# A change to a kernel

A Trainium2 kernel in Tile. Each change is traced through the code before it is run; then its result is given, and at the end why.

## The inputs

From the reference program:

~~~python
D_MODEL = 1024
BATCH = 1
SEQ = 512
DEPTH = 1
POOL_WINDOWS = (2, 4, 8, 16)
POOL_GROUPS = 4
POOL_GROUP_DIM = 128
POOL_WIDTH = POOL_GROUPS * POOL_GROUP_DIM
ATTN_HEADS = 8
ATTN_HEAD_DIM = 128
ATTN_WIDTH = ATTN_HEADS * ATTN_HEAD_DIM
KV_DIM = ATTN_HEAD_DIM
IDX_HEADS = 4
IDX_DIM = 64
TOPK_MAX = 256
Q_BLOCK = 128
N_BUCKETS = 32
MAX_DISTANCE = 128
N_MEM = 256
MEM_HEADS = 4
MEM_HEAD_DIM = 128
MEM_WIDTH = MEM_HEADS * MEM_HEAD_DIM
D_FF = -(-8 * D_MODEL // (3 * 256)) * 256
EPS = 1e-6
IN_SPLITS = (POOL_WIDTH, ATTN_WIDTH, KV_DIM, KV_DIM, IDX_HEADS * IDX_DIM, IDX_DIM, IDX_HEADS, D_MODEL, D_MODEL)
IN_WIDTH = sum(IN_SPLITS)
DEPTH_2 = 2
HEAD_DIM = 64
ATTN_WIDTH_2 = D_MODEL
N_Q_HEADS = ATTN_WIDTH_2 // HEAD_DIM
N_KV_HEADS = N_Q_HEADS // 4
Q_PER_KV = N_Q_HEADS // N_KV_HEADS
KV_WIDTH = N_KV_HEADS * HEAD_DIM
WINDOW = 128
ATTN_BLOCK = 128
D_INNER = D_MODEL
SSM_HEAD_DIM = 64
N_SSM_HEADS = D_INNER // SSM_HEAD_DIM
N_SSM_GROUPS = 2
D_STATE = 128
def setup_inputs(seed=0):
    out = dict(first_inputs(seed))
    for name, value in second_inputs(seed + 1).items():
        if name != "x":
            out[name + "_2"] = value
    return out
def setup_inputs(seed=0):
    import zlib
    import numpy as np
    out = dict(_drawn_inputs(seed))
    spreads = {}
    factors = {'norm_mix_post': 3.158,
     'pool_scale': 2.955,
     'norm_mem_pre': 3.69,
     'norm_mem_post': 3.562,
     'norm_ffn_pre': 3.335,
     'norm_ffn_post': 4.828,
     'conv_b_2': 7.653,
     'd_skip_2': 3.964,
     'ssm_norm_w_2': 24.552,
     'sinks_2': 4.912}
    for name, (base, spread) in spreads.items():
        noise = np.random.default_rng([zlib.crc32(name.encode()), seed]).standard_normal(out[name].shape)
        drawn = base * np.exp(spread * noise) if base else spread * noise
        out[name] = __import__('jax').numpy.asarray(drawn.astype(out[name].dtype))
    for name, factor in factors.items():
        out[name] = (out[name] * factor).astype(out[name].dtype)
    return out
~~~

## The kernel

This version passes the check below. Parts that the changes do not touch are left out, as marked.

~~~python
import math
from contextlib import ExitStack
import numpy as np
import concourse.bass as bass
from concourse import mybir
F32 = mybir.dt.float32
F32R = mybir.dt.float32r
AF = mybir.ActivationFunctionType
ALU = mybir.AluOpType
P = 128
S = 512
D = 1024
KD = D // P
NEG = -1.0e30
D_FF = 2816
KF = D_FF // P
ALPHA = 4.0 ** 0.25
TAIL = {"mix": 4, "mem": 8, "ffn": 2, "l0": 3, "l1": 3}
SLOPES = [2.0 ** (-0.5 * h) for h in range(1, 17)]
VEC = {}
def _vec_layout():
    off = 0
# ... lines 23 to 33 left out
NVEC = _vec_layout()
class Kern:
    SLOTS = {"G": 34, "R": 34, "acc": 2, "sq": 2, "ht": 2, "rs": 2}
    HALVES = (slice(0, 256), slice(256, 512))
    def __init__(self, ctx, tc, aps, taps=None):
        self.ctx, self.tc, self.nc, self.a = ctx, tc, tc.nc, aps
        self.taps = taps or {}
        pool = lambda name, **kw: ctx.enter_context(tc.tile_pool(name=name, **kw))
        self.cp = pool("const", bufs=1)
        self.wp = pool("wts", bufs=3)
        self.rp = pool("acts", bufs=1)
        self.sp = pool("small", bufs=1)
        self.pp = pool("psum", bufs=1, space=bass.MemoryType.PSUM)
        self.dp = pool("scratch", bufs=1, space=bass.MemoryType.DRAM)
        self.n = 0
    def nm(self, s):
        self.n += 1
        return f"{s}_{self.n}"
    def f(self, tag, dt=F32):
        return self.rp.tile([P, S], dt, tag=tag, bufs=self.SLOTS[tag], name=self.nm(tag))
    def r(self, tag):
        return self.f(tag, F32R)
    def s(self, tag, shape, bufs=1, dt=F32):
        return self.sp.tile(list(shape), dt, tag=tag, bufs=bufs, name=self.nm(tag))
    def ps(self, tag="mm"):
        return self.pp.tile([P, S], F32, tag=tag, bufs={"mm": 4, "lg": 2, "tr": 2}[tag], name=self.nm("ps" + tag))
    def col(self, name, j):
        off, n = VEC[name]
        return self.vec[:, off + j : off + j + 1]
    def tap(self, name, tiles):
        if name in self.taps:
            for k, t in enumerate(tiles):
                self.nc.sync.dma_start(self.taps[name][k], t)
    def weights(self, src, n=1024, pool=False):
        nc = self.nc
        raw = self.wp.tile([P, 1024], F32, tag="wraw", bufs=3, name=self.nm("wraw"))
        nc.sync.dma_start(raw[:, :n], src)
        hi = self.wp.tile([P, 1024], F32R, tag="whi", bufs=3, name=self.nm("whi"))
        lo = self.wp.tile([P, 1024], F32R, tag="wlo", bufs=2, name=self.nm("wlo"))
        nc.scalar.copy(hi[:, :n], raw[:, :n])
        eng = nc.gpsimd if pool else nc.vector
        eng.tensor_tensor(lo[:, :n], raw[:, :n], hi[:, :n].bitcast(F32), ALU.subtract)
        return hi, lo
    def split(self, src, hi, lo, scale=None):
        nc = self.nc
        if scale is None:
            nc.scalar.copy(hi, src)
            nc.vector.tensor_tensor(lo, src, hi.bitcast(F32), ALU.subtract)
        else:
            nc.scalar.activation(hi, src, AF.Copy, scale=scale)
            nc.vector.scalar_tensor_tensor(lo, src, scale, hi.bitcast(F32), ALU.mult, ALU.subtract)
    def pair(self, src, tag, scale=None, w=S):
        hi, lo = self.r(tag), self.r(tag)
        self.split(src[:, :w], hi[:, :w], lo[:, :w], scale)
        return hi, lo
    def mm3(self, out, w, xs, m=P, start=True, stop=True, woff=0):
        nc = self.nc
        whi, wlo = w
        n = len(xs)
        for k, (xh, xl) in enumerate(xs):
            c = slice(woff + k * m, woff + (k + 1) * m)
            nc.tensor.matmul(out, whi[:, c], xh, start=start and k == 0, stop=False)
            nc.tensor.matmul(out, whi[:, c], xl, start=False, stop=False)
        for k, (xh, xl) in enumerate(xs):
            c = slice(woff + k * m, woff + (k + 1) * m)
            nc.tensor.matmul(out, wlo[:, c], xh, start=False, stop=stop and k == n - 1)
    def proj(self, src, xs, n=1024, m=P, cols=slice(0, S), w=None):
        w = w or self.weights(src, n)
        pt = self.ps()
        xs = [(a[:, cols], b[:, cols]) for a, b in xs]
        o = pt[:m, : xs[0][0].shape[1]]
        self.mm3(o, w, xs, m)
        return o
    def sumsq(self, src, acc, first):
        nc = self.nc
        if first:
            self.last_sq = nc.scalar.activation(acc, src, AF.Square)
        else:
            t = self.f("sq")[:, : acc.shape[1]]
            self.last_sq = nc.scalar.activation(t, src, AF.Square)
            nc.gpsimd.tensor_tensor(acc, acc, t, ALU.add)
    def rstd(self, rs, acc, eps, scale=1.0):
        nc = self.nc
        pt = self.ps("tr")[:, : acc.shape[1]]
        nc.tensor.matmul(pt, self.ones, acc, start=True, stop=True)
        self.inv_sqrt(rs, pt, acc, eps, scale)
    def inv_sqrt(self, rs, src, u, eps, scale=1.0):
        nc = self.nc
        nc.vector.tensor_scalar(u, src, scale, eps, ALU.mult, ALU.add)
        with self.tc.issue_after(self.last_sq.ins):
            nc.scalar.preload_act_table_set("natural_log_exp_and_others")
        with self.tc.issue_after(nc.cur_bb.bb.instructions[-1]):
            nc.scalar.activation(rs, src, AF.Ln, bias=self.epst[eps], scale=scale)
        nc.scalar.activation(rs, rs, AF.Exp, scale=-0.5)
        y = self.f("sq")[:, : rs.shape[1]]
        nc.scalar.activation(y, rs, AF.Square)
        nc.vector.scalar_tensor_tensor(y, y, -0.5, u, ALU.mult, ALU.mult)
        nc.vector.scalar_tensor_tensor(rs, y, 1.5, rs, ALU.add, ALU.mult)
    def pre_norm(self, gname, h):
        nc = self.nc
        acc, rs = self.f("acc"), self.f("rs")
        def half(c):
            for k in range(KD):
                self.sumsq(self.x[k][:, c], acc[:, c], k == 0)
            self.rstd(rs[:, c], acc[:, c], 1e-6)
            for k in range(KD):
                t = self.f("ht")[:, c]
                nc.vector.scalar_tensor_tensor(t, self.x[k][:, c], self.col(gname, k), rs[:, c], ALU.mult, ALU.mult)
                self.split(t, h[k][0][:, c], h[k][1][:, c])
        return half
    def pairs(self, tag, n=KD):
        return [(self.r(tag), self.r(tag)) for _ in range(n)]
    def pre_scale(self, gname, h):
        nc = self.nc
        acc, rs = self.f("acc"), self.f("G")
        def each(k, c, x):
            g = self.col(gname, k)
            hi, lo = (t[:, c] for t in h[k])
            nc.scalar.activation(hi, x, AF.Copy, scale=g)
            nc.vector.scalar_tensor_tensor(lo, x, g, hi.bitcast(F32), ALU.mult, ALU.subtract)
            self.sumsq(x, acc[:, c], k == 0)
        return each, lambda c: self.rstd(rs[:, c], acc[:, c], 1e-6), rs
    def pump(self, n=99):
        for _ in range(n):
            if next(self.pending, None) is None:
                break
    def tail(self, load, mm, use, chain, n):
        full = slice(0, S)
        for j in range(KD - n):
            use(j, full, mm(j, load(j), full))
# ... lines 164 to 182 left out
        def use(j, c, pt):
            nc.scalar.copy(os_[j][:, c], pt)
            self.sumsq(pt, acc[:, c], j == 0)
# ... lines 186 to 199 left out
    def load_x(self):
        xs = []
        for k in range(KD):
            t = self.f("G")
            self.nc.sync.dma_start(t, self.a["xT"][k])
            xs.append(t)
        return xs
    def load(self, name, shape, eng=None):
        t = self.cp.tile(list(shape), F32, tag=name, name=name)
        (eng or self.nc.scalar).dma_start(t, self.a[name])
        return t
    def consts(self):
# ... lines 212 to 216 left out
        self.ones = self.cp.tile([P, P], F32, tag="ones", name="ones")
        nc.vector.memset(self.ones, 1.0 / D)
        self.epst = {}
        for i, v in enumerate((1e-6, 4e-6, 1e-5, 4e-5)):
            t = self.cp.tile([P, 1], F32, tag=f"eps{i}", name=f"eps{i}")
            nc.vector.memset(t, v)
            self.epst[v] = t
    def bias_tables(self):
        nc, a = self.nc, self.a
        tab = self.load("table", [32, 8])
        self.tv = self.dp.tile([8, P, 640], F32, tag="ts", name="ts")
        for c in (0, 320):
            oh = self.f("G")[:32, :320]
            nc.scalar.dma_start(oh, a["onehot"][:, c : c + 320])
            pt = self.ps("tr")
            nc.tensor.matmul(pt[:8, :320], tab, oh, start=True, stop=True)
            v = self.f("G")[:8, :320]
            nc.vector.tensor_copy(v, pt[:8, :320])
            nc.scalar.dma_start(self.tv[:, :, c : c + 320], v.unsqueeze(1).broadcast_to([8, P, 320]))
    def toeplitz(self, h):
        t = self.f("G")
        sap = self.tv[:, :, :]
        self.nc.scalar.dma_start(t, bass.AP(tensor=sap.tensor, offset=sap.offset + 127 + 640 * P * h, ap=[[639, P], [1, S]]))
        return t
    def topk_scores(self, i, qi, ki, wtok):
        nc = self.nc
        N = (i + 1) * P
# ... lines 244 to 248 left out
            pt = self.ps("lg")
# ... lines 250 to 260 left out
    def topk_mask(self, score):
        nc = self.nc
        N = score.shape[1]
# ... lines 264 to 282 left out
        return m
    def softmax_rows(self, pt, bias, pr, sink=None):
        nc = self.nc
        st = self.s("st", (P, 5), 8)
        mx, nm, sm, rc, es = (st[:, j : j + 1] for j in range(5))
# ... lines 288 to 294 left out
        nc.scalar.activation(pr, src, AF.Exp, bias=nm, accum_out=sm)
# ... lines 296 to 300 left out
    def mixer(self):
        nc, a = self.nc, self.a
        h = self.h
        W = iter(range(32))
# ... lines 305 to 323 left out
        def pool_out(g):
            pt = self.ps()
            self.mm3(pt, pwt, [pooled[g]], woff=g * P)
            t = self.f("ht")
            nc.scalar.activation(t, pt, AF.Copy, scale=self.col("pool_scale", g))
            mixed.append(self.pair(t, "R"))
        for g in range(4):
# ... lines 331 to 348 left out
            if g:
                pool_out(g - 1)
        k = self.pair(unit(), "G", scale=P ** -0.5)
        pool_out(3)
        pt = unit()
# ... lines 354 to 360 left out
        for j in range(7):
            qs.append(self.pair(unit(), "R"))
            if j % 2 and j < 7:
                masks[3 - j // 2] = self.topk_mask(sc[3 - j // 2])
        self.bias_tables()
        mrg, ga = [], []
        for j in range(8):
            pg = unit()
            t = self.f("sq")
            nc.scalar.activation(t, pg, AF.Tanh, scale=0.5)
            pa = self.proj(a["w_proj_pool"][j], mixed, 512)
            m = self.f("R")
            nc.vector.scalar_tensor_tensor(m, t, 1.0, pa, ALU.add, ALU.mult)
            mrg.append(m)
        def logits(hd):
            tb = self.toeplitz(hd)
            prs = []
            for i in range(4):
                N = (i + 1) * P
                pt = self.ps("lg")[:, :N]
                q = slice(i * P, N)
                qh, ql = qs[hd]
                for n, (l, r) in enumerate(((qh, k[0]), (qh, k[1]), (ql, k[0]))):
                    nc.tensor.matmul(pt, l[:, q], r[:, :N], start=n == 0, stop=n == 2)
                pr = self.f("G")[:, :N]
                nc.gpsimd.tensor_tensor(pr, tb[:, 384 - P * i :], self.cmask if i == 0 else masks[i], ALU.add)
                self.softmax_rows(pt, pr, pr)
                prs.append(pr)
            return prs
        def values(hd, prs):
            pos = self.ps("mm")
            for kt in range(4):
                n = S - kt * P
                ptt = self.ps("tr")
                for i in range(kt, 4):
                    nc.tensor.transpose(ptt[:, (i - kt) * P : (i - kt + 1) * P], prs[i][:, kt * P : (kt + 1) * P], self.ident)
                th, tl = self.r("ht")[:, :n], self.r("sq")[:, :n]
                self.split(ptt[:, :n], th, tl)
                ks = slice(kt * P, (kt + 1) * P)
                o = pos[:, kt * P :]
                nc.tensor.matmul(o, v[0][:, ks], th, start=kt == 0, stop=False, skip_group_check=True)
                nc.tensor.matmul(o, v[0][:, ks], tl, start=False, stop=False, skip_group_check=True)
                nc.tensor.matmul(o, v[1][:, ks], th, start=False, stop=kt == 3, skip_group_check=True)
            return self.pair(pos, "R")
        att, prs = [], None
        for hd in range(9):
            nxt = logits(hd) if hd < 8 else None
            if hd < 8:
                pg = unit()
                t = self.f("R")
                nc.scalar.activation(t, pg, AF.Tanh, scale=0.5)
                ga.append(t)
            if prs is not None:
                att.append(values(hd - 1, prs))
            prs = nxt
        merged = []
        for j in range(8):
            pb = self.proj(a["w_proj_attn"][j], att)
            t = self.f("sq")
            nc.vector.scalar_tensor_tensor(t, ga[j], 1.0, pb, ALU.add, ALU.mult)
            nc.vector.tensor_tensor(t, t, mrg[j], ALU.add)
            merged.append(self.pair(t, "G"))
        self.h = self.pairs("R")
        self.x = self.load_x()
# ... lines 425 to 428 left out
    def mem_kv(self):
        nc, a = self.nc, self.a
        self.spill = self.dp.tile([8, P, S], F32, tag="spill", name="spill")
        acc, rs = self.f("acc")[:, :256], self.f("rs")[:, :256]
        ms, m, pks = [], [], []
        def load_mem(j):
            t = self.f("R")
            nc.sync.dma_start(t, a["memT"][j])
            ms.extend((t[:, :256], t[:, 256:]))
        def keys(ws, ks):
            for k in ks:
                c = slice(k * P, (k + 1) * P)
                for pt, (wh, wl) in ws:
                    nc.tensor.matmul(pt, wh[:, c], m[k][0], start=k == 0, stop=False)
                    nc.tensor.matmul(pt, wh[:, c], m[k][1], start=False, stop=False)
                    nc.tensor.matmul(pt, wl[:, c], m[k][0], start=False, stop=k == 7)
        load_mem(0)
        ws = [(self.ps()[:, :256], self.weights(a["w_k_mem"][0]))]
        load_mem(1)
        ws.append((self.ps()[:, :256], self.weights(a["w_k_mem"][1])))
        load_mem(2)
        load_mem(3)
        pks += [w[0] for w in ws]
        for j in range(4):
            hl = self.r("R"), self.r("R")
            for k in (2 * j, 2 * j + 1):
                c = slice(256 * (k % 2), 256 * (k % 2) + 256)
                hi, lo = (t[:, c] for t in hl)
                g = self.col("norm_mem_kv", k)
                nc.scalar.activation(hi, ms[k], AF.Copy, scale=g)
                nc.vector.scalar_tensor_tensor(lo, ms[k], g, hi.bitcast(F32), ALU.mult, ALU.subtract)
                m.append((hi, lo))
                keys(ws, [k])
        self.x = self.load_x()
        for j in (2, 3):
            w = (self.ps()[:, :256], self.weights(a["w_k_mem"][j]))
            pks.append(w[0])
            keys([w], range(8))
        for k in range(8):
# ... lines 468 to 471 left out
        for t in range(2):
            nc.tensor.matmul(pr[:, t : t + 1], acc[:, t * P : (t + 1) * P], self.ones[:, :1], start=True, stop=True)
        self.inv_sqrt(rt, pr[:, :2], self.s("ru", (P, 2)), 1e-6)
        for j in range(4):
# ... lines 476 to 478 left out
            self.split(t, k[:, :256], k[:, 256:])
            nc.scalar.dma_start(self.spill[j], k.bitcast(F32))
        self.h = self.pairs("G")
        norm = self.pre_norm("norm_mix_pre", self.h)
        pts = [self.ps() for _ in range(2)]
        for c in range(4):
            if c < 2:
                norm(self.HALVES[c])
            wh, wl = self.weights(a["w_v_mem"][c])
            for kk in range(2):
                k = 2 * c + kk
                ws = slice(512 * kk, 512 * kk + 512)
                for t in range(2):
                    ts_ = slice(t * P, (t + 1) * P)
                    nc.tensor.matmul(pts[t], m[k][0][:, ts_], wh[:, ws], start=k == 0, stop=False)
                    nc.tensor.matmul(pts[t], m[k][0][:, ts_], wl[:, ws], start=False, stop=False)
                    nc.tensor.matmul(pts[t], m[k][1][:, ts_], wh[:, ws], start=False, stop=k == 7)
        for t in range(2):
            hi, lo = self.r("R"), self.r("R")
            r = rt[:, t : t + 1]
            nc.scalar.activation(hi, pts[t], AF.Copy, scale=r)
            nc.vector.scalar_tensor_tensor(lo, pts[t], r, hi.bitcast(F32), ALU.mult, ALU.subtract)
            nc.scalar.dma_start(self.spill[4 + 2 * t], hi.bitcast(F32))
            nc.scalar.dma_start(self.spill[5 + 2 * t], lo.bitcast(F32))
    def memory(self):
        nc, a = self.nc, self.a
        h = self.h
        kv = [self.r("G") for _ in range(8)]
        for i in range(8):
            nc.sync.dma_start(kv[i].bitcast(F32), self.spill[i])
        self.mk = [(t[:, :256], t[:, 256:]) for t in kv[:4]]
        self.mv = [kv[4:6], kv[6:8]]
        q = self.pairs("G", 4)
        for c in self.HALVES:
            for j in range(4):
                t = self.f("ht")[:, c]
                nc.vector.tensor_tensor(t, self.proj(a["w_q_mem"][j], h, cols=c), self.rs[:, c], ALU.mult)
                self.split(t, q[j][0][:, c], q[j][1][:, c])
                if c.start == 0:
                    self.pump(2)
            self.pump()
        def logits(hd):
            kh, kl = self.mk[hd]
            qh, ql = q[hd]
            prs = []
            for i in range(4):
                pt = self.ps("lg")[:, :256]
                qq = slice(i * P, (i + 1) * P)
                for n, (l, r) in enumerate(((qh, kh), (qh, kl), (ql, kh))):
                    nc.tensor.matmul(pt, l[:, qq], r[:, :256], start=n == 0, stop=n == 2)
                pr = self.f("R")[:, :256]
                self.softmax_rows(pt, None, pr)
                prs.append(pr)
            return prs
        def values(hd, prs):
            pos = self.ps("mm")
            for kt in range(2):
                ptt = self.ps("tr")
                for i in range(4):
                    nc.tensor.transpose(ptt[:, i * P : (i + 1) * P], prs[i][:, kt * P : (kt + 1) * P], self.ident)
                th, tl = self.r("ht"), self.r("sq")
                self.split(ptt, th, tl)
                vh, vl = (t[:, hd * P : (hd + 1) * P] for t in self.mv[kt])
                nc.tensor.matmul(pos, vh, th, start=kt == 0, stop=False)
                nc.tensor.matmul(pos, vh, tl, start=False, stop=False)
                nc.tensor.matmul(pos, vl, th, start=False, stop=kt == 1)
            return self.pair(pos, "R")
        att, prs = [], None
        for hd in range(5):
            nxt = logits(hd) if hd < 4 else None
            if prs is not None:
                att.append(values(hd - 1, prs))
            prs = nxt
        self.h = self.pairs("G")
        scale, end, self.rs = self.pre_scale("norm_ffn_pre", self.h)
        self.xd = self.dp.tile([KD, P, S], F32, tag="xd", name="xd")
        def each(k, c, x):
            scale(k, c, x)
            nc.scalar.dma_start(self.xd[k][:, c], x)
        self.post_norm(lambda j: self.weights(a["w_o_mem"][j], 512), lambda j, w, c: self.proj(None, att, cols=c, w=w),
                       TAIL["mem"], "norm_mem_post", 1e-6, "R", lambda k, c: self.x[k][:, c], each, end)
        self.tap("x_mem", self.x)
    def ffn(self):
# ... lines 562 to 564 left out
        def hidden(fb, c):
            hi, lo = (t[:, c] for t in hid[fb])
            rs = self.rs[:, c]
            pg = self.proj(a["w_gate"][fb], h, cols=c)
            g = self.f("ht")[:, c]
            nc.vector.tensor_tensor(g, pg, rs, ALU.mult)
            t = self.f("sq")[:, c]
            nc.scalar.activation(t, g, AF.Tanh, scale=0.5)
            nc.vector.scalar_tensor_tensor(g, t, 1.0, g, ALU.add, ALU.mult)
            pu = self.proj(a["w_up"][fb], h, cols=c)
            y = self.f("sq")[:, c]
            nc.vector.tensor_tensor(y, pu, rs, ALU.mult)
            nc.vector.tensor_tensor(y, y, g, ALU.mult)
            self.split(y, hi, lo, 0.5)
        hid += self.pairs("R", 2)
        for c in self.HALVES:
            for fb in range(2):
                hidden(fb, c)
                if c.start == 0:
                    self.pump(4)
            self.pump()
        for fb in range(2, KF):
            hid += self.pairs("R" if fb < 17 else "G", 1)
            hidden(fb, slice(0, S))
        def load(j):
            return [self.weights(a["w_down"][j][:, c * P : min(c + 8, KF) * P], min(8, KF - c) * P) for c in (0, 8, 16)]
        def mm(j, w, cols):
            pt = self.ps()[:, : cols.stop - cols.start]
            for i, c in enumerate((0, 8, 16)):
                self.mm3(pt, w[i], [(x[:, cols], y[:, cols]) for x, y in hid[c : c + 8]], start=i == 0, stop=i == 2)
            return pt
        def src(k, c):
            t = self.s("xt", (P, 256), 3)
            nc.scalar.dma_start(t, self.xd[k][:, c])
            return t
        self.h = self.pairs("G")
        self.post_norm(load, mm, TAIL["ffn"], "norm_ffn_post", 1e-6, "G", src,
                       lambda k, c, t: self.split(t, self.h[k][0][:, c], self.h[k][1][:, c]))
    def l2_consts(self):
        nc, a = self.nc, self.a
        self.tril = self.load("tril", [P, P])
        self.dist = self.load("dist", [P, 256])
        self.sinks = self.load("sinks", [P, 32])
        self.small = self.load("small16", [16, 4])
        sel = self.load("sel", [48, 16])
        self.sel = self.cp.tile([48, 16 * 64], F32R, tag="selr", name="selr")
        nc.vector.tensor_copy(self.sel.rearrange("p (h d) -> p h d", d=64), sel.unsqueeze(2).broadcast_to([48, 16, 64]))
    def hybrid(self, L):
        nc, a = self.nc, self.a
        W = a["w_in2"][L]
        h = self.h
        e16 = lambda: self.f("G")[:16, :]
        xr, e, uu, sm, dtf, acs, seg = (e16() for _ in range(7))
        nc.scalar.dma_start(seg, a["segs"])
        cw0, _ = VEC[f"conv_w{L}"]
        cwh = self.s("cwh", (P, 60))
        nc.vector.tensor_scalar(cwh, self.vec[:, cw0 : cw0 + 60], 0.5, None, ALU.mult)
        def conv_part(y, j, c, pt, before=None):
            cw = lambda w: cwh[:, w * 12 + j : w * 12 + j + 1]
            n = pt.shape[1]
            z = y[:, c]
            nc.scalar.activation(z, pt, AF.Identity, scale=cw(3), bias=cwh[:, 48 + j : 49 + j])
            for s in (1, 2, 3):
                nc.vector.scalar_tensor_tensor(z[:, s:], pt[:, : n - s], cw(3 - s), z[:, s:], ALU.mult, ALU.add)
                if before is not None:
                    m = before.shape[1]
                    nc.vector.scalar_tensor_tensor(z[:, :s], before[:, m - s :], cw(3 - s), z[:, :s], ALU.mult, ALU.add)
        def conv_end(y, o, c):
            th = self.f("sq")[:, c]
            nc.scalar.activation(th, y[:, c], AF.Tanh)
            nc.vector.scalar_tensor_tensor(o[:, c], th, 1.0, y[:, c], ALU.add, ALU.mult)
        def conv(j, tag):
            c = slice(0, S)
            y, o = self.f("ht"), self.f(tag)
            conv_part(y, j, c, self.proj(W[4 + j], h))
            conv_end(y, o, c)
            return o
        BC = [self.f("R") for _ in range(4)]
        edge = [self.s("edge", (P, 4), 4) for _ in range(4)]
        for i, c in enumerate(self.HALVES):
            pt = self.proj(a["w_dt"][L], h, 128, 16, cols=c)
            nc.vector.tensor_scalar(xr[:, c], pt, self.small[:, L : L + 1], None, ALU.add)
            for j in range(4):
                pt = self.proj(W[12 + j], h, cols=c)
                y = self.f("ht")
                conv_part(y, 8 + j, c, pt, edge[j][:, :3] if i else None)
                if i == 0:
                    nc.vector.tensor_copy(edge[j][:, :3], pt[:, 253:])
# ... lines 653 to 655 left out
            self.pump()
        nc.scalar.activation(e, xr, AF.Abs)
        nc.scalar.activation(e, e, AF.Exp, scale=-1.0)
        nc.vector.tensor_scalar(uu, e, 1.0, None, ALU.add)
        nc.vector.scalar_tensor_tensor(sm, uu, -1.0, e, ALU.add, ALU.subtract)
        nc.scalar.activation(uu, uu, AF.Ln)
        nc.vector.tensor_scalar(e, e, 0.5, -1.0, ALU.mult, ALU.add)
        nc.vector.tensor_tensor(sm, sm, e, ALU.mult)
        nc.vector.tensor_tensor(uu, uu, sm, ALU.add)
        nc.vector.scalar_tensor_tensor(dtf, xr, 0.0, uu, ALU.max, ALU.add)
        av = self.s("av", (16, 1), 2)
        nc.scalar.activation(av, self.small[:, 2 + L : 3 + L], AF.Exp)
        nc.vector.tensor_scalar(av, av, -1.0, None, ALU.mult)
        nc.vector.tensor_scalar(e, dtf, av, None, ALU.mult)
        nc.vector.tensor_tensor_scan(acs, seg, e, 0.0, ALU.mult, ALU.add)
        ahl = self.s("ahl", (48, S), dt=F32R)
        nc.vector.memset(ahl.bitcast(F32), 0.0)
        self.split(acs, ahl[0:16, :], ahl[32:48, :])
        B, C = BC[:2], BC[2:]
        ptd = self.ps("tr")
        for c in range(4):
            cc = slice(c * P, (c + 1) * P)
            nc.tensor.transpose(ptd[:, c * 16 : c * 16 + 16], dtf[:, cc], self.ident[:16, :16])
            nc.tensor.transpose(ptd[:, 64 + c * 16 : 80 + c * 16], acs[:, cc], self.ident[:16, :16])
        dtt = self.s("dtt", (P, 128))
        nc.vector.tensor_copy(dtt, ptd[:, :128])
        dtok, atok = dtt[:, :64], dtt[:, 64:]
        pl = self.ps("tr")
        nc.tensor.matmul(pl[:, :64], self.ident[:, P - 1 :].broadcast_to([P, P]), atok, start=True, stop=True)
        cdec = self.s("cdec", (P, 64))
        nc.scalar.activation(cdec, pl[:, :64], AF.Exp)
        dend = self.s("dend", (P, 64))
        nc.vector.tensor_tensor(dend, pl[:, :64], atok, ALU.subtract)
        nc.scalar.activation(dend, dend, AF.Exp)
        nc.vector.tensor_tensor(dend, dend, dtok, ALU.mult)
        xs = [conv(0, "G"), conv(1, "G")]
        cb = []
        for g in range(2):
            pt = self.ps("lg")
            for c in range(4):
                cc = slice(c * P, (c + 1) * P)
                nc.tensor.matmul(pt[:, cc], B[g][:, cc], C[g][:, cc], start=True, stop=True)
            t = self.f("R")
            t3, p3 = (z.rearrange("p (c l) -> p c l", l=P) for z in (t, pt))
            nc.vector.tensor_tensor(t3, p3, self.tril.unsqueeze(1).broadcast_to([P, 4, P]), ALU.mult)
            cb.append(t)
        bt = []
        for c in range(3):
            cc = slice(c * P, (c + 1) * P)
            ptb = self.ps("tr")
            for g in range(2):
                nc.tensor.transpose(ptb[:, g * P : (g + 1) * P], B[g][:, cc], self.ident)
            if c != 1:
                bb = self.f("G")
            b = bb[:, 256 * (c % 2) : 256 * (c % 2) + 256]
            nc.scalar.copy(b, ptb[:, :256])
            bt.append(b)
        d3 = lambda t: t.rearrange("p (h d) -> p h d", d=64)
        bc = lambda t, o: t[:, o : o + 8].unsqueeze(2).broadcast_to([P, 8, 64])
        xdt = {}
        prevs = {}
        def tokens(g):
            for c in range(4):
                cc = slice(c * P, (c + 1) * P)
                ptx = self.ps("tr")
                for j in range(4):
                    nc.tensor.transpose(ptx[:, j * P : (j + 1) * P], xs[4 * g + j][:, cc], self.ident)
                xdt[g, c] = self.f("G")
                o = c * 16 + 8 * g
                nc.vector.tensor_tensor(d3(xdt[g, c]), d3(ptx), bc(dtok, o), ALU.mult)
                if c == 3:
                    break
                xe = self.f("ht")
                nc.vector.tensor_tensor(d3(xe), d3(ptx), bc(dend, o), ALU.mult)
                pst = self.ps("lg")
                nc.tensor.matmul(pst, bt[c][:, g * P : (g + 1) * P], xe, start=True, stop=True)
                prev = self.f("R")
                if c == 0:
                    nc.scalar.copy(prev, pst)
                else:
                    nc.vector.tensor_tensor(d3(prev), d3(prevs[g, c - 1]), bc(cdec, o), ALU.mult)
                    nc.vector.tensor_tensor(prev, prev, pst, ALU.add)
                prevs[g, c] = prev
        for j in range(2, 4):
            xs.append(conv(j, "G"))
        xs.append(conv(4, "G"))
        tokens(0)
        for j in range(5, 8):
            xs.append(conv(j, "G"))
        def decay(hd):
            pb = self.ps("lg")
            nc.tensor.matmul(pb, self.sel[:, hd * 64 : hd * 64 + 1].broadcast_to([48, P]), ahl, start=True, stop=True)
            df = self.f("R")
            for c in range(4):
                cc = slice(c * P, (c + 1) * P)
                nc.vector.tensor_scalar(df[:, cc], pb[:, cc], atok[:, c * 16 + hd : c * 16 + hd + 1], 0.0, ALU.subtract, ALU.min)
            nc.scalar.activation(df, df, AF.Exp)
            nc.gpsimd.tensor_tensor(df, df, cb[hd // 8], ALU.mult)
            return df
        def heads(j, ws):
            g = j // 4
            pyd = self.ps("tr")
            for e_ in range(2):
                hd = (2 * j + e_) % 8
                for c in range(4):
                    cc = slice(c * P, (c + 1) * P)
                    nc.tensor.matmul(pyd[64 * e_ : 64 * e_ + 64, cc], xdt[g, c][:, hd * 64 : hd * 64 + 64], ws[e_][:, cc],
                                     start=c == 0, stop=c == 3, skip_group_check=True)
            pe = self.ps("lg")
            nc.tensor.matmul(pe, self.sel[:, j * P : (j + 1) * P], ahl, start=True, stop=True)
            ee = self.f("sq")
            nc.scalar.activation(ee, pe, AF.Exp)
            pyo = self.ps("tr")
            for c in range(1, 4):
                cc = slice(c * P, (c + 1) * P)
                o = (j % 4) * P
                nc.tensor.matmul(pyo[:, cc], prevs[g, c - 1][:, o : o + P], C[g][:, cc], start=c == 1, stop=c == 3, skip_group_check=True)
            y = xs[j]
            nc.vector.scalar_tensor_tensor(y, y, self.col(f"d_skip{L}", j), pyd, ALU.mult, ALU.add)
            nc.vector.tensor_tensor(ee[:, P:], ee[:, P:], pyo[:, P:], ALU.mult)
            nc.vector.tensor_tensor(y[:, P:], y[:, P:], ee[:, P:], ALU.add)
        cat = [None] * 16
        acc = None
        ws = [decay(0), decay(1)]
        for j in range(8):
            g = j // 4
            pz = self.proj(W[24 + j], h)
            t = self.f("ht")
            nc.scalar.activation(t, pz, AF.Tanh, scale=0.5)
            nc.vector.scalar_tensor_tensor(t, t, 1.0, pz, ALU.add, ALU.mult)
            nxt = [decay(2 * j + 2), decay(2 * j + 3)] if j < 7 else None
            if j == 3:
                tokens(1)
            heads(j, ws)
            ws = nxt
            y = xs[j]
            nc.vector.tensor_tensor(y, y, t, ALU.mult)
            if j % 4 == 0:
                acc = self.f("acc")
            self.sumsq(y, acc, j % 4 == 0)
            if j % 4 == 3:
                rs = self.f("rs")
                self.rstd(rs, acc, 4e-5, 2.0)
                for i in range(4 * g, 4 * g + 4):
                    t = self.f("ht")
                    nc.vector.scalar_tensor_tensor(t, xs[i], self.col(f"ssm_norm{L}", i), rs, ALU.mult, ALU.mult)
                    cat[8 + i] = self.pair(t, "R")
        kt = [self.pair(self.proj(W[j], h), "G") for j in range(2)]
        vs = []
        for i in range(8):
            t = self.r("G")[:, :384].rearrange("p (g c) -> p g c", g=2)
            nc.gpsimd.memset(t[:, :, 64:128].bitcast(F32), 0.0)
            vs.append(t)
        vh, vl = vs[:4], vs[4:]
        pv = [self.ps("mm") for _ in range(2)]
        for c in range(2):
            wh, wl = self.weights(W[2 + c])
            for t in range(4):
                o = pv[t // 2][:, 256 * (t % 2) : 256 * (t % 2) + 256]
                tt = slice(t * P, (t + 1) * P)
                for kk in range(4):
                    k = 4 * c + kk
                    ws = slice(256 * kk, 256 * kk + 256)
                    st = k == 0 and t % 2 == 0
                    nc.tensor.matmul(o, h[k][0][:, tt], wh[:, ws], start=st, stop=False, skip_group_check=True)
                    nc.tensor.matmul(o, h[k][0][:, tt], wl[:, ws], start=False, stop=False, skip_group_check=True)
                    nc.tensor.matmul(o, h[k][1][:, tt], wh[:, ws], start=False, stop=k == 7, skip_group_check=True)
        for t in range(4):
            src = pv[t // 2][:, 256 * (t % 2) : 256 * (t % 2) + 256].rearrange("p (g e d) -> p g e d", g=2, e=2)
            for e_ in range(2):
                o = slice(128 * e_, 128 * e_ + 64)
                self.split(src[:, :, e_, :], vh[t][:, :, o], vl[t][:, :, o])
        def scores(j, e_, q):
            qh, ql = q
            kh, kl = kt[j // 4]
            head = (2 * (j // 4) + e_) * 4 + j % 4
            rows = slice(64 * e_, 64 * e_ + 64)
            al = self.s("al", (P, 256), 2)
            nc.gpsimd.tensor_scalar(al, self.dist, -SLOPES[head], 1.0, ALU.mult, ALU.mult)
            prs = []
            for b in range(4):
                qq = slice(b * P, (b + 1) * P)
                lo_ = max(0, b - 1) * P
                n = (b + 1) * P - lo_
                kk = slice(lo_, lo_ + n)
                pt = self.ps("lg")[:, :n]
                for i, (l, r) in enumerate(((qh, kh), (qh, kl), (ql, kh))):
                    nc.tensor.matmul(pt, l[rows, qq], r[rows, kk], start=i == 0, stop=i == 2)
                pr = self.s("pr", (P, 256), 6)[:, :n]
                self.softmax_rows(pt, al[:, 256 - n :], pr, self.sinks[:, 16 * L + head : 16 * L + head + 1])
                prs.append(pr)
            return prs
        def values(j, e_, prs, pos):
            pts = []
            for half in range(2):
                ptt = self.ps("tr")
                w = 0
                for kb in (2 * half, 2 * half + 1):
                    for b in (kb, kb + 1):
                        if b > 3:
                            continue
                        src = prs[b][:, P:] if (b == kb and b > 0) else prs[b][:, :P]
                        nc.tensor.transpose(ptt[:, w : w + P], src, self.ident)
                        w += P
                th, tl = self.r("ht")[:, :w], self.r("sq")[:, :w]
                self.split(ptt[:, :w], th, tl)
                pts.append((th, tl))
            for kb in range(4):
                th, tl = (t[:, 256 * (kb % 2) : min(256 * (kb % 2) + 256, t.shape[1])] for t in pts[kb // 2])
                w = th.shape[1]
                o = pos[:, kb * P : kb * P + w]
                vhs, vls = (t[kb][:, j // 4, 64 * e_ : 64 * e_ + 128] for t in (vh, vl))
                st = kb == 0 and e_ == 0
                sp_ = kb == 3 and e_ == 1
                nc.tensor.matmul(o, vhs, th, start=st, stop=False, skip_group_check=True)
                nc.tensor.matmul(o, vhs, tl, start=False, stop=False, skip_group_check=True)
                nc.tensor.matmul(o, vls, th, start=False, stop=sp_, skip_group_check=True)
        q = self.pair(self.proj(W[16], h), "G", 0.125)
        for j in range(8):
            pr0 = scores(j, 0, q)
            pz = self.proj(W[32 + j], h)
            t = self.f("R")
            nc.scalar.activation(t, pz, AF.Tanh, scale=0.5)
            nc.vector.scalar_tensor_tensor(t, t, 1.0, pz, ALU.add, ALU.mult)
            pr1 = scores(j, 1, q)
# ... lines 881 to 892 left out
        def load(j):
            return [self.weights(a["w_out2"][L][j][:, i * 1024 : i * 1024 + 1024]) for i in range(2)]
        def mm(j, w, c):
            pt = self.ps()[:, : c.stop - c.start]
            for i in range(2):
                xs_ = [(cat[q][0][:, c], cat[q][1][:, c]) for q in order[8 * i : 8 * i + 8]]
                self.mm3(pt, w[i], xs_, start=i == 0, stop=i == 1)
            return pt
        def use(j, c, pt):
            v = vs[j][:, c]
            nc.vector.scalar_tensor_tensor(v, h[j][0][:, c].bitcast(F32), ALPHA, pt, ALU.mult, ALU.add)
            nc.vector.scalar_tensor_tensor(v, h[j][1][:, c].bitcast(F32), ALPHA, v, ALU.mult, ALU.add)
            if j == 0:
                nc.gpsimd.tensor_copy(acc[:, c], v)
            else:
                nc.gpsimd.tensor_tensor(acc[:, c], acc[:, c], v, ALU.add)
            self.sumsq(v, acc2[:, c], j == 0)
        def chain(c):
            pm, pq = self.ps("lg")[:, :256], self.ps("tr")[:, :256]
            nc.tensor.matmul(pm, self.ones, acc[:, c], start=True, stop=True)
            nc.tensor.matmul(pq, self.ones, acc2[:, c], start=True, stop=True)
            r, var = rs[:, c], acc2[:, c]
            nc.scalar.activation(acc[:, c], pm, AF.Square)
            nc.vector.tensor_tensor(var, pq, acc[:, c], ALU.subtract)
            nc.vector.tensor_scalar(var, var, 0.0, None, ALU.max)
            self.inv_sqrt(r, var, acc[:, c], 1e-5)
            yield 1
            for k in range(KD):
                v = vs[k][:, c]
                b = self.col(f"ln_b{L}", k)
                nc.vector.tensor_tensor(v, v, pm, ALU.subtract)
                nc.vector.scalar_tensor_tensor(v, v, self.col(f"ln_g{L}", k), r, ALU.mult, ALU.mult)
                if L == 0:
                    hi, lo = (t[:, c] for t in self.h[k])
                    nc.scalar.activation(hi, v, AF.Identity, bias=b)
                    nc.vector.scalar_tensor_tensor(lo, v, b, hi.bitcast(F32), ALU.add, ALU.subtract)
                else:
                    nc.scalar.activation(v, v, AF.Identity, bias=b)
                    nc.scalar.dma_start(a["out"][k][:, c], v)
                yield 1
        self.tail(load, mm, use, chain, TAIL[f"l{L}"])
def build(tc, aps, taps=None, stop=None):
    with ExitStack() as ctx:
        ctx.enter_context(tc.manual_schedule(engines={mybir.EngineType.SP}))
        k = Kern(ctx, tc, aps, taps)
        k.consts()
        k.mem_kv()
        for name, fn in (("mixer", k.mixer), ("l2c", k.l2_consts), ("memory", k.memory), ("ffn", k.ffn),
                         ("l0", lambda: k.hybrid(0)), ("l1", lambda: k.hybrid(1))):
            fn()
            if stop == name:
                break
        k.pump()
def _units(w):
    K, M = w.shape
    return np.ascontiguousarray(
        w.reshape(K // P, P, M // P, P).transpose(2, 1, 0, 3).reshape(M // P, P, K))
def _rows(w, n):
    K, M = w.shape
    return np.ascontiguousarray(
        w.reshape(K // P // n, n, P, M).transpose(0, 2, 1, 3).reshape(K // P // n, P, n * M))
# ... lines 954 to 973 left out
    sel = np.zeros((48, 16), np.float32)
# ... lines 975 to 979 left out
def layout(inp):
    A = {k: np.asarray(v) for k, v in inp.items()}
# ... lines 982 to 1027 left out
def kernel(**inputs):
# ... lines 1029 to 1033 left out
    aps = {n: nc.dram_tensor(n, a.shape, mybir.dt.from_np(a.dtype), kind="ExternalInput").ap() for n, a in arrays.items()}
    aps["out"] = nc.dram_tensor("out", (KD, P, S), F32, kind="ExternalOutput").ap()
# ... lines 1036 to 1041 left out
~~~

## The check

Each version is built for the chip and then run in the instruction-level simulator with its race detector on. The run must end, and the outputs must be finite and agree with the reference within bounds. A version can fail by a data race, a semaphore race, a deadlock, NaN or inf, wrong values, a read of memory that it has not written, or a refusal by the build. The simulator fills memory that was never written with NaN and refuses most reads of bytes that still belong to an earlier tile. Tile gives a tile its slot at its first write; tiles of one tag take their slots in the order in which the code first writes them, while other ready work may be reordered; a deadlock over slots is found when the kernel is built. The race detector takes semaphore waits and drains, with what follows from them, as order. Queue order serves between TensorE's matmuls and transposes, except in the row-tile case below; on another engine it does not order a compute instruction's write after an earlier compute instruction's read, whatever the distance. It also counts as data races, when nothing orders them, two engines on one PSUM bank and 32-partition quadrant, reads included; two matmuls from different row tiles of one tiling mode into one bank and quadrant; and two Pool instructions in which different Q7 cores both read or both write the same 16 partitions, the cores being counted from each operand's start partition. A wait on an engine's compute instruction covers its earlier compute instructions. Most reads of SBUF or PSUM bytes last written under another tensor's name are refused, padding included.

## Change 1, to the kernel above

~~~diff
--- before.py
+++ after.py
@@ -69,10 +69,12 @@
         raw = self.wp.tile([P, 1024], F32, tag="wraw", bufs=3, name=self.nm("wraw"))
         nc.sync.dma_start(raw[:, :n], src)
         hi = self.wp.tile([P, 1024], F32R, tag="whi", bufs=3, name=self.nm("whi"))
-        lo = self.wp.tile([P, 1024], F32R, tag="wlo", bufs=2, name=self.nm("wlo"))
+        lo = self.wp.tile([P, 1024], F32R, tag="wlo", bufs=3, name=self.nm("wlo"))
         nc.scalar.copy(hi[:, :n], raw[:, :n])
         eng = nc.gpsimd if pool else nc.vector
-        eng.tensor_tensor(lo[:, :n], raw[:, :n], hi[:, :n].bitcast(F32), ALU.subtract)
+        for o in range(0, n, 512):
+            c = slice(o, min(o + 512, n))
+            eng.tensor_tensor(lo[:, c], raw[:, c], hi[:, c].bitcast(F32), ALU.subtract)
         return hi, lo
     def split(self, src, hi, lo, scale=None):
         nc = self.nc
@@ -503,11 +505,6 @@
     def memory(self):
         nc, a = self.nc, self.a
         h = self.h
-        kv = [self.r("G") for _ in range(8)]
-        for i in range(8):
-            nc.sync.dma_start(kv[i].bitcast(F32), self.spill[i])
-        self.mk = [(t[:, :256], t[:, 256:]) for t in kv[:4]]
-        self.mv = [kv[4:6], kv[6:8]]
         q = self.pairs("G", 4)
         for c in self.HALVES:
             for j in range(4):
@@ -517,6 +514,12 @@
                 if c.start == 0:
                     self.pump(2)
             self.pump()
+            if c.start == 0:
+                kv = [self.r("G") for _ in range(8)]
+                for i in range(8):
+                    nc.sync.dma_start(kv[i].bitcast(F32), self.spill[i])
+        self.mk = [(t[:, :256], t[:, 256:]) for t in kv[:4]]
+        self.mv = [kv[4:6], kv[6:8]]
         def logits(hd):
             kh, kl = self.mk[hd]
             qh, ql = q[hd]
@@ -607,8 +610,8 @@
         self.sinks = self.load("sinks", [P, 32])
         self.small = self.load("small16", [16, 4])
         sel = self.load("sel", [48, 16])
-        self.sel = self.cp.tile([48, 16 * 64], F32R, tag="selr", name="selr")
-        nc.vector.tensor_copy(self.sel.rearrange("p (h d) -> p h d", d=64), sel.unsqueeze(2).broadcast_to([48, 16, 64]))
+        self.sel = self.cp.tile([48, 16], F32R, tag="selr", name="selr")
+        nc.vector.tensor_copy(self.sel, sel)
     def hybrid(self, L):
         nc, a = self.nc, self.a
         W = a["w_in2"][L]
@@ -680,6 +683,8 @@
         dtt = self.s("dtt", (P, 128))
         nc.vector.tensor_copy(dtt, ptd[:, :128])
         dtok, atok = dtt[:, :64], dtt[:, 64:]
+        natok = self.s("natok", (P, 64))
+        nc.vector.tensor_scalar(natok, atok, -1.0, None, ALU.mult)
         pl = self.ps("tr")
         nc.tensor.matmul(pl[:, :64], self.ident[:, P - 1 :].broadcast_to([P, P]), atok, start=True, stop=True)
         cdec = self.s("cdec", (P, 64))
@@ -742,17 +747,23 @@
         tokens(0)
         for j in range(5, 8):
             xs.append(conv(j, "G"))
-        def decay(hd):
-            pb = self.ps("lg")
-            nc.tensor.matmul(pb, self.sel[:, hd * 64 : hd * 64 + 1].broadcast_to([48, P]), ahl, start=True, stop=True)
-            df = self.f("R")
-            for c in range(4):
-                cc = slice(c * P, (c + 1) * P)
-                nc.vector.tensor_scalar(df[:, cc], pb[:, cc], atok[:, c * 16 + hd : c * 16 + hd + 1], 0.0, ALU.subtract, ALU.min)
-            nc.scalar.activation(df, df, AF.Exp)
-            nc.gpsimd.tensor_tensor(df, df, cb[hd // 8], ALU.mult)
-            return df
-        def heads(j, ws):
+        def decay(j):
+            ee = self.f("R")
+            dfs = []
+            for e_ in range(2):
+                hd = 2 * j + e_
+                pb = self.ps("lg")
+                nc.tensor.matmul(pb, self.sel[:, hd : hd + 1].broadcast_to([48, P]), ahl, start=True, stop=True)
+                df = self.f("R")
+                for c in range(4):
+                    cc = slice(c * P, (c + 1) * P)
+                    nc.scalar.activation(df[:, cc], pb[:, cc], AF.Exp, bias=natok[:, c * 16 + hd : c * 16 + hd + 1])
+                rows = slice(64 * e_, 64 * e_ + 64)
+                nc.scalar.activation(ee[rows, P:], pb[rows, P:], AF.Exp)
+                nc.vector.scalar_tensor_tensor(df, df, 1.0, cb[hd // 8], ALU.min, ALU.mult)
+                dfs.append(df)
+            return dfs, ee
+        def heads(j, ws, ee):
             g = j // 4
             pyd = self.ps("tr")
             for e_ in range(2):
@@ -761,10 +772,6 @@
                     cc = slice(c * P, (c + 1) * P)
                     nc.tensor.matmul(pyd[64 * e_ : 64 * e_ + 64, cc], xdt[g, c][:, hd * 64 : hd * 64 + 64], ws[e_][:, cc],
                                      start=c == 0, stop=c == 3, skip_group_check=True)
-            pe = self.ps("lg")
-            nc.tensor.matmul(pe, self.sel[:, j * P : (j + 1) * P], ahl, start=True, stop=True)
-            ee = self.f("sq")
-            nc.scalar.activation(ee, pe, AF.Exp)
             pyo = self.ps("tr")
             for c in range(1, 4):
                 cc = slice(c * P, (c + 1) * P)
@@ -776,17 +783,17 @@
             nc.vector.tensor_tensor(y[:, P:], y[:, P:], ee[:, P:], ALU.add)
         cat = [None] * 16
         acc = None
-        ws = [decay(0), decay(1)]
+        ws = decay(0)
         for j in range(8):
             g = j // 4
             pz = self.proj(W[24 + j], h)
             t = self.f("ht")
             nc.scalar.activation(t, pz, AF.Tanh, scale=0.5)
             nc.vector.scalar_tensor_tensor(t, t, 1.0, pz, ALU.add, ALU.mult)
-            nxt = [decay(2 * j + 2), decay(2 * j + 3)] if j < 7 else None
+            nxt = decay(j + 1) if j < 7 else None
             if j == 3:
                 tokens(1)
-            heads(j, ws)
+            heads(j, *ws)
             ws = nxt
             y = xs[j]
             nc.vector.tensor_tensor(y, y, t, ALU.mult)
~~~

### Trace

1. Hunks in order.
 - `weights`: tag `wlo` goes from 2 to 3 slots of 4096 B; the subtract runs per 512 columns.
 - `memory`: the eight `kv` tiles (tag G) and their SP loads from `spill` move behind the first half of the `q` loop; `mk`/`mv` are set after both halves.
 - `l2_consts`: `selr` goes from [48, 1024] to [48, 16].
 - `hybrid`: new `natok` [P, 64] in the small pool.
 - `decay(j)`: handles both heads, with `ee` and two `df` in R, two `pb` in "lg"; Exp reads PSUM with a bias, and the min follows the Exp.
 - `heads`: loses `pe` and takes `ee`. The caller uses `decay(0)`, `decay(j + 1)` and `heads(j, *ws)`.

2. Split subtract. For n=1024 the slices are 0:512 and 512:1024. For n=768 (`w_down` from block 16, 6 blocks) they are 0:512 and 512:768. For n=512 and n=128 there is one slice. Every column of `lo[:, :n]` is written once. If `pool` is set, both Pool instructions start at partition 0, so core k keeps partitions 16k to 16k+15; they write disjoint columns and read only `raw` and `hi`. Readers such as `wlo[:, c]` lie in written columns and Tile tracks both writers. Closed.

3. Space. Growth is wlo +4096, selr 4096 to 64 = -4032, natok +256: net +320 B. The visible total:
 - acts: (34+34+2+2+2+2) x 2048 = 155648.
 - wts: 9 x 4096 = 36864. Running sum 192512.
 - small: pr 6144, xt 3072, al 2048, ahl 2048, dtt 512, cdec, dend and natok 256 each, cwh about 256, st 8 x 32, and edge, av and ru about 224: near 15328.
 - const: ones, ident, cmask and tril 512 each, dist 1024, sinks 128, the rest some hundreds; plus `vec`, roughly 1 KiB by the names used.
 The sum lands near 212300 against about 208 KiB. The Trainium skill's SBUF page gives about 208 KiB usable on trn2. `_vec_layout`, `consts` and the top-k tiles are left out, so the sum cannot be formed exactly. The growth is only 320 B, and the selr cut almost pays for wlo. No overflow follows from printed lines; a small risk stays.

4. Can the moved `kv` loads deadlock? SP is manually scheduled, so its order is: four `w_q_mem` loads, eight kv loads, four more weight loads. The eight `q` tiles are all first written by `split` in half 0, before kv. Tag G holds merged 16, x 8, mixer's rs 1 and q 8 = 33 of 34. kv then needs slots that merged gives back. Those are given back by the output matmuls of the mixer's tail (its lines are left out), whose weights precede on SP. After release, x 8 + rs 1 + q 8 + kv 8 = 25. Does freeing need the second-half weights? `self.pump()` has already emitted the remaining chain before kv, and that chain does not need `w_q_mem`. No cycle appears.

5. Who reads kv first? `logits(0)` through `self.mk`, assigned after both loop trips. `kv` is bound in the trip with `c.start == 0`, always the first. `spill[0..7]` is written by `scalar.dma_start` in `mem_kv`: 0 to 3 keys, 4 to 7 values. Tile puts waits between those writes and these reads, and the tiles are filled under their own names. `self.h = self.pairs("G")` comes later: h 16 + x 8 + two rs = 26, once q and kv are released. Closed.

6. `sel`. The old column hd*64+d equalled `sel[:, hd]`, so column hd:hd+1 broadcast to [48, 128] gives the same stationary matrix. The old code also used a step-0 broadcast. `tensor_copy` to [48, 16] F32R has equal shapes and writes all 16 columns. The [48, 128] slice in `heads`, the printed user of the expansion, is removed.

7. `natok`. It is -atok, [128, 64], fully written by VectorE from `dtt[:, 64:]`. Bias column c*16+hd reaches 63 at c=3, hd=15. `exp(pb + natok)` equals `exp(pb - atok)`. The bias is a [P, 1] fp32 SBUF operand, legal for ScalarE with a PSUM input. The single slot is reused for L=1 under Tile's release tracking.

8. Is min after exp the same? min(exp(d), 1) = exp(min(d, 0)), since exp is monotone. On the masked side (l < p) d is positive and can reach the summed |dt*A| over a chunk. Above about 88 the Exp gives +inf. Then `scalar_tensor_tensor(df, df, 1.0, cb, ALU.min, ALU.mult)` takes min(inf, 1) = 1 before the product, and `cb` is zero there by `tril`: 1*0 = 0, not inf*0. A NaN would need d itself NaN, and `acs` is finite. Outputs stay finite. Whether an intermediate inf occurs depends on undisplayed inputs, and the stated requirement is on outputs. Residual risk.

9. `ee`. Old `pe` rows 0-63 held head 2j and rows 64-127 head 2j+1. Now `ee[rows, P:] = exp(pb[rows, P:])` with hd=2j+e_: same values. For j=7, e_=1: hd=15, rows 64:128. Columns 0:128 are never written; are they read? `heads` uses `ee[:, P:]` only, in both the multiply and the add. Both row halves are written before that multiply. Closed.

10. R slots. Each `decay` takes 3 and two sets overlap: 6. At j=3: BC 4, cb 2, prevs 6, decay 6 = 18, then cat +8 = 26. At j=7: BC 4, cb 2, prevs 6, decay 3, cat 16 = 31 even without early release, under 34. `ee` is first written after the first `df`, which is only slot order, since both belong to one call. For L=1 the previous layer's 32 cat tiles are released by output matmuls already issued. Tag sq is relieved.

11. PSUM. Each `pb` takes one of two lg banks; its readers are ScalarE only (four Exp plus one), so no second engine reads the bank. Tile orders the next matmul there behind them. Dropping `pe` removes one lg use. The column-half writes of `pyd` are unchanged. The VectorE STT replaces a Pool multiply: df and cb start at partition 0, in SBUF, same quadrant.

12. Table loads: `decay` uses Exp beside Tanh and Square. The pinned preload in `inv_sqrt` and its `issue_after` edges point backward to earlier instructions, so the new activations create no backward edge and no cycle.

13. Weighing. No certain fault was found. The riskiest new access is the unclamped Exp into `df`, closed by `ALU.min` ahead of `ALU.mult`; next is the partially written `ee`, closed by `ee[:, P:]`. Left over are the tight SBUF total and the possible intermediate inf. The forecast is that the version passes.

Verdict before the run: it passes the check (chance of passing: 80 in 100).

### Result

The version produced NaN or inf.

~~~text
NonfiniteError: dt.float32@pslg_1777_8925_set:[[512, 128], [1, 128]]_acted has 4119 nonfinite elements, 25.140380859375%
~~~

## Trying a fix

Step 8 foresaw this inf but trusted `ALU.min`. The message's [[512, 128], [1, 128]] is one `pb[:, cc]`; 4119 of its 16384 activated elements are nonfinite. The check stops at the Exp itself, before the min. The repair must bound the exponent at 0 before Exp; only `decay` has the slip.

~~~diff
--- before.py
+++ after.py
@@ -758,5 +758,6 @@
                 for c in range(4):
                     cc = slice(c * P, (c + 1) * P)
-                    nc.scalar.activation(df[:, cc], pb[:, cc], AF.Exp, bias=natok[:, c * 16 + hd : c * 16 + hd + 1])
+                    nc.vector.tensor_scalar(df[:, cc], pb[:, cc], natok[:, c * 16 + hd : c * 16 + hd + 1], 0.0, ALU.add, ALU.min)
+                nc.scalar.activation(df, df, AF.Exp)
                 rows = slice(64 * e_, 64 * e_ + 64)
                 nc.scalar.activation(ee[rows, P:], pb[rows, P:], AF.Exp)
~~~

Every exponent for `df` is now at most 0, so its Exp is at most 1, and the later `ALU.min` changes nothing. No tile or slot is added. VectorE now reads `pb` beside the ScalarE Exp for `ee`, but Tile orders two engines on one bank. `ee` still takes the unclamped `pb`, as `pe` did before, and keeps its values. A later fault hidden by this stop is the main risk, and a small one. Chance of passing: 89 in 100.

The patched version passed the check.

The pass confirms that clamping before the Exp removes the inf; it was not run on a chip. The patch cures the fault and gives up a part of the change: `natok` no longer rides as the Exp bias, and VectorE reads `pb` again beside the Exp for `ee`. The `ALU.min` with 1.0 is now redundant. The try's "must bound the exponent at 0" is too strict: with that `ALU.min` kept, a bound above 0 but safely below 88 would also keep the Exp finite and give the same `df`.

## Why change 1 failed

The deciding rule comes from the check: an activation result must itself be finite, masked elements included. Before the change, `ALU.subtract, ALU.min` with 0.0 bounded the exponent ahead of the Exp, also at the l < p positions that `tril` masks.

On a chip (not run) min(inf, 1) times a masked 0 should give 0, so likely only the checker objects.

The trace in hindsight. Step 8 reached the place and dismissed it, because "the stated requirement is on outputs". The check also lists "NaN or inf" among the failures without limiting it to outputs. Step 13 repeated the error: `ALU.min` guards the product, not what the Exp instruction writes.

With 128 tokens per chunk, an average `|e|` of only about 0.7 per token passes 88 across it. Step 7 checked the algebra `exp(pb + natok)` without its range.

The byte sum in step 3 (155648 + 36864 = 192512, small about 15328, growth 320) and the slot counts in steps 4 and 10 recount correctly. The patched version adds no tile and passed, so the SBUF worry in steps 3 and 13 is settled for the check.

To carry over. When a change moves a clamp from before an Exp to after it, bound the exponent over every element the instruction computes, masked ones included, because this check rejects an inf in an intermediate result even if a later min and mask would remove it.
